# A change to a kernel

A Trainium2 kernel in raw Bass. Each change is traced through the code before it is run; then its result is given, and at the end why.

## The inputs

From the reference program:

~~~python
D_MODEL = 1024
BATCH = 1
SEQ = 1024
DEPTH = 2
DEC_BATCH = 1
DEC_SEQ = 32
PAST_LEN = 1024
CHUNK = 64
QBLOCK = 128
D_MIX = D_MODEL
M_HEADS = 8
M_DK = 64
M_DV = 64
M_WIDTH = M_HEADS * M_DV
A_HEADS = 8
NOPE_DIM = 64
ROPE_DIM = 32
V_DIM = 64
A_WIDTH = A_HEADS * V_DIM
Q_RANK = 256
KV_RANK = 256
ROPE_THETA = 10000.0
D_FF = -(-8 * D_MODEL // (3 * 256)) * 256
RMS_EPS = 1e-6
F_BIAS_INIT = 3.0
ATTN_SCALE = (NOPE_DIM + ROPE_DIM) ** -0.5
IN_SIZES = (M_HEADS * M_DK, M_HEADS * M_DK, M_WIDTH, M_WIDTH, 2 * M_HEADS, Q_RANK, KV_RANK, ROPE_DIM)
D_IN = 2 * M_HEADS * M_DK + 2 * M_WIDTH + 2 * M_HEADS + Q_RANK + KV_RANK + ROPE_DIM
kernel_name = "hymba_mlstm_mla_streaming_step"
_drawn_inputs = setup_inputs
def setup_inputs(seed: int = 0) -> dict:
    key = jax.random.key(seed)
    ks = jax.random.split(key, 24)
    f32 = jnp.float32
    def nrm(k, shape, scale):
        return jax.random.normal(k, shape, f32) * scale
    def gain(k, shape):
        return 1.0 + 0.05 * jax.random.normal(k, shape, f32)
    b_gates = jnp.concatenate([nrm(ks[8], (DEPTH, M_HEADS), 0.1),
                               F_BIAS_INIT + nrm(ks[9], (DEPTH, M_HEADS), 0.5)], axis=-1)
    return {
        "x_prompt": nrm(ks[0], (BATCH, SEQ, D_MODEL), 1.0),
        "x_sample": nrm(ks[1], (DEC_BATCH, DEC_SEQ, D_MODEL), 1.0),
        "cache_ckv": nrm(ks[2], (DEPTH, DEC_BATCH, PAST_LEN, KV_RANK), 1.0),
        "cache_krope": nrm(ks[3], (DEPTH, DEC_BATCH, PAST_LEN, ROPE_DIM), 1.0),
        "state_mlstm_C": nrm(ks[4], (DEPTH, DEC_BATCH, M_HEADS, M_DK, M_DV), 0.5),
        "state_mlstm_n": nrm(ks[5], (DEPTH, DEC_BATCH, M_HEADS, M_DK), 0.5),
        "state_mlstm_m": nrm(ks[6], (DEPTH, DEC_BATCH, M_HEADS), 1.0),
        "g_pre_mix": gain(ks[10], (DEPTH, D_MODEL)),
        "g_post_mix": gain(ks[11], (DEPTH, D_MODEL)),
        "g_pre_ffn": gain(ks[12], (DEPTH, D_MODEL)),
        "g_post_ffn": gain(ks[13], (DEPTH, D_MODEL)),
        "w_in": nrm(ks[7], (DEPTH, D_MODEL, D_IN), D_MODEL ** -0.5),
        "b_gates": b_gates,
        "g_mlstm_head": gain(ks[14], (DEPTH, M_WIDTH)),
        "g_q_norm": gain(ks[15], (DEPTH, Q_RANK)),
        "w_uq": nrm(ks[16], (DEPTH, Q_RANK, A_HEADS * (NOPE_DIM + ROPE_DIM)), Q_RANK ** -0.5),
        "g_kv_norm": gain(ks[17], (DEPTH, KV_RANK)),
        "w_ukv": nrm(ks[18], (DEPTH, KV_RANK, A_HEADS * (NOPE_DIM + V_DIM)), KV_RANK ** -0.5),
        "w_out": nrm(ks[19], (DEPTH, D_MIX, D_MODEL), D_MIX ** -0.5),
        "w_ffn_in": nrm(ks[20], (DEPTH, D_MODEL, 2 * D_FF), D_MODEL ** -0.5),
        "w_ffn_out": nrm(ks[21], (DEPTH, D_FF, D_MODEL), D_FF ** -0.5),
    }
def setup_inputs(seed=0):
    import zlib
    import numpy as np
    out = dict(_drawn_inputs(seed))
    spreads = {}
    factors = {'g_q_norm': 4.183}
    for name, (base, spread) in spreads.items():
        noise = np.random.default_rng([zlib.crc32(name.encode()), seed]).standard_normal(out[name].shape)
        drawn = base * np.exp(spread * noise) if base else spread * noise
        out[name] = jnp.asarray(drawn.astype(out[name].dtype))
    for name, factor in factors.items():
        out[name] = (out[name] * factor).astype(out[name].dtype)
    return out
~~~

## The kernel

This version passes the check below. Parts that the changes do not touch are left out, as marked.

~~~python
from contextlib import ExitStack
import concourse.bass as bass
from concourse import mybir
F32 = mybir.dt.float32
F32R = mybir.dt.float32r
ALU = mybir.AluOpType
ACT = mybir.ActivationFunctionType
AX = mybir.AxisListType.X
P = 128
D = 1024
KT = D // P
SEQ, DEC, PAST = 1024, 32, 1024
T = SEQ + DEC
NG = 3
TG = T // NG
LAYERS = 2
HEADS, HD = 8, 64
PAIRS = HEADS // 2
ROPE = 32
RANK = 256
DFF = 2816
FT = DFF // P
FG = FT // 2
CH = 9
TP = CH * P
CG = 3
KEYS = T + PAST
HB = HD + 1
SLAB = 1024
BANK = 512
# ... lines 31 to 35 left out
RAW_PAIRS, RAW_LATENT, RAW_UQ, RAW_UKV, RAW_OUT, RAW_FFN = (1, 0), (9, 8), (11, 10), (12, 11), (13, 12), (17, 16)
RAW_USES, RAW_PLAIN = (50, 49), 48
SLAB_PAIRS, SLAB_LATENT, SLAB_UQ, SLAB_OUT, SLAB_FFN = (0, 0), (8, 8), (10, 10), (11, 11), (14, 14)
SPLIT_USES = (36, 36, 23, 1, 1)
FFN_STEPS = ((1, 14), (2, 1), (0, 15), (1, 15), (2, 2), (0, 16))
FFN_LAST = ((1, 34), (2, 21), (0, 35), (1, 35), (2, 22))
SET_PAIRS, SET_OUT, SET_FFN = 0, (20, 1), (23, 4)
SET_USES = (85, 66)
# ... lines 44 to 46 left out
OUT_WHOLE = KT - 2
# ... lines 48 to 51 left out
BLOCKS = [(_kt, _kt * P, 512) for _kt in range(4)] + [(_kt, max(512, _kt * P), SEQ) for _kt in range(8)]
NB, NHALF = len(BLOCKS), 4
MAX_BLOCKS = [(_i, _k, min(_k + BANK, (_i + 1) * P)) for _i in range(SEQ // P) for _k in range(0, (_i + 1) * P, BANK)]
NM = len(MAX_BLOCKS)
def encoder_step(nc, a, o):
    with ExitStack() as ctx:
        base = -(-nc.sbuf_base // 32) * 32
        room = (nc.sbuf_usable_end - base) // 32 * 32
        ctx.enter_context(nc.sbuf_tensor("arena", [P, room // 4], F32))
        place = [0]
        def home(name, col, cols, dt=F32, rows=P):
            return nc.alloc_sbuf_tensor_at(name, [rows, cols], dt, offset=base + 4 * col)
# ... lines 64 to 68 left out
        def sem(name):
            return ctx.enter_context(nc.semaphore(name))
        X = sb("residual", KT * T)
        Y = sb("branch", KT * T)
        STAGE = place[0]
        HH, HL = sb("act_hi", KT * T, F32R), sb("act_lo", KT * T, F32R)
        RH, RL = sb("small_hi", 3 * SLAB + 64, F32R), sb("small_lo", 3 * SLAB + 64, F32R)
        RAW = sb("slab_raw", 2 * SLAB)
        SH, SL = sb("slab_hi", 2 * SLAB, F32R), sb("slab_lo", 2 * SLAB, F32R)
        W2 = sb("work", 2 * T)
        SS = sb("sum_squares", T)
        RS = sb("rstd", T)
        N4COL = place[0]
        N4 = sb("gates_by_token", CH * 32)
        UCOL = place[0]
        UROW = sb("b_minus_m", TP, rows=8)
        TRIG = home("trig", UCOL, T)[64:128, :]
        IDN = sb("identity", P)
# ... lines 87 to 96 left out
        SMALL = sb("small", 64)
# ... lines 98 to 100 left out
        PS = ctx.enter_context(nc.psum_tensor("acc", [P, 8 * BANK], F32))
        x_spill = nc.dram_tensor("x_spill", [P, KT * T], F32, kind="Internal").ap()
        def bank(b, w, rows=(0, P), off=0):
            return PS[rows[0]:rows[1], b * BANK + off:b * BANK + off + w]
        def pset(s, rows=(0, P)):
            return PS[rows[0]:rows[1], 3 * s * BANK:3 * (s + 1) * BANK].rearrange("p (n c) -> p n c", n=3)[:, :, 0:TG]
        def by(ap, n):
            return ap.rearrange("p (n c) -> p n c", n=n)
        def slab_parts(slot, c0, c1):
            if slot >= 2:
                at = (2 * T, 0, SLAB)[slot - 2]
                return RH[:, at + c0:at + c1], RL[:, at + c0:at + c1]
            return SH[:, slot * SLAB + c0:slot * SLAB + c1], SL[:, slot * SLAB + c0:slot * SLAB + c1]
        def xt(k):
            return X[:, k * T:(k + 1) * T]
        def yt(k):
            return Y[:, k * T:(k + 1) * T]
# ... lines 118 to 125 left out
        def gain(layer, which, k):
            at = (layer * 4 + which) * KT + k
# ... lines 128 to 133 left out
        def cs(c, rows=(0, P), cols=(0, 2 * HB)):
# ... lines 135 to 151 left out
        KH = [home(f"k_hi{i}", c + 2 * SEQ, SEQ, F32R) for i, c in enumerate((HEAD0, HEAD1))]
        KL = [home(f"k_lo{i}", c + 3 * SEQ, SEQ, F32R) for i, c in enumerate((HEAD0, HEAD1))]
        NAT, QA = home("latent_rows", HEAD1, CH * 288), home("sample_absorbed", HEAD1 + CH * 288, 512)
        OCH, OCL = home("sample_latent_hi", HEAD1 + CH * 288, 512, F32R), home("sample_latent_lo", HEAD1 + CH * 288 + 512, 512, F32R)
        W0 = STAGE + 16 * T
        WKH, WKL = home("w_ukv_hi", W0, 2 * SLAB, F32R), home("w_ukv_lo", W0 + 2 * SLAB, 2 * SLAB, F32R)
        CN = home("cache_ckv_rows", W0 + 4 * SLAB, 2048)
# ... lines 159 to 161 left out
        IDR, CMR = home("identity_r", W0 + TP + 8, P, F32R), home("causal_r", W0 + TP + 8 + P, P, F32R)
        CT = Y[:, 4 * T:6 * T]
        PTT = Y[:, 4 * T:4 * T + 2048]
        QS, PT9 = home("sample_q", N4COL, 256), home("sample_p_new", N4COL, 256)
        KRF = Y[64:96, 6 * T:6 * T + KEYS]
        KRRAW = 7 * T
        VN = X[:, 0:8 * 768]
        QF = X[0:96, 6144:6144 + SEQ]
        KF = X[0:64, 7168:7168 + SEQ], W2[0:64, T:T + SEQ]
        WUKT = W2[0:64, 0:2048]
        PR = [SS[:, 0:BANK], SS[:, BANK:2 * BANK], RS[:, 0:BANK], RS[:, BANK:2 * BANK]]
        const_loaded, x_loaded = sem("const_loaded"), [sem(f"x_loaded{i}") for i in range(5)]
        first_loaded, gain_loaded = sem("first_loaded"), sem("gain_loaded")
        raw_landed = [sem("raw_landed0"), sem("raw_landed1")]
        gate_raw_landed, uq_landed = sem("gate_raw_landed"), [sem("uq_landed0"), sem("uq_landed1")]
        raw_free = [sem("raw_free0"), sem("raw_free1")]
# ... lines 178 to 185 left out
        sum_part, sum_added, sum_sq, ss_added = sem("sum_part"), sem("sum_added"), sem("sum_square"), sem("ss_added")
# ... lines 187 to 201 left out
        mout_done = sem("mout_done")
        cache_loaded, rows_known = sem("cache_loaded"), sem("rows_known")
# ... lines 204 to 210 stand in the diff
        qf_ready, qhi_ready, q_split = sem("qf_ready"), sem("qhi_ready"), sem("q_split")
        k_proj, kf_ready, khi_ready, k_split = sem("k_proj"), sem("kf_ready"), sem("khi_ready"), sem("k_split")
        v_proj, v_even, v_odd, v_ones = sem("v_proj"), sem("v_even_taken"), sem("v_odd_taken"), sem("v_ones")
        smax_ready, smax_taken, max_ready = sem("smax_ready"), sem("smax_taken"), sem("max_ready")
        m_turned, m_ready = sem("m_turned"), sem("m_ready")
        s_ready, p_exp, pv_done = sem("s_ready"), sem("p_exp"), sem("pv_done")
        rden_ready, prompt_out = sem("rden_ready"), sem("prompt_out")
        sq_proj, sq_nope, sq_rope = sem("sample_q_proj"), sem("sample_q_nope"), sem("sample_q_rope")
        absorbed, qa_ready = sem("sample_absorbed"), sem("sample_qa_ready")
        ss_scores, ss_max, ss_exp, ss_probs = sem("sample_scores"), sem("sample_max"), sem("sample_exp"), sem("sample_probs")
        ss_turned, pt_first, pt_second = sem("sample_turned"), sem("sample_pt_first"), sem("sample_pt_second")
        ss_mixed, oc_hi, oc_lo, ss_wide, attn_out = sem("sample_mixed"), sem("sample_oc_hi"), sem("sample_oc_lo"), sem("sample_wide"), sem("attn_out")
        mix_hi, mix_ready = sem("mix_hi"), sem("mix_ready")
        ff_ready = sem("ff_ready")
# ... lines 225 to 337 left out
        def _(pool):
# ... lines 339 to 341 left out
            def split(l, slot, use, landed, count, to=None, to_use=None):
# ... lines 343 to 345 left out
                raw = RAW[:, slot * SLAB:(slot + 1) * SLAB]
# ... lines 347 to 353 left out
            for l in range(LAYERS):
# ... lines 355 to 368 left out
                pool.wait_ge(lat_ready, l * 4 + 2)
                pool.wait_ge(kr_full, l + 1)
# ... lines 371 to 377 stand in the diff
                        pool.drain()
                        pool.tensor_tensor(lo, raw, hi, ALU.subtract)
                    pool.drain().then_inc(wkv_ready, 1)
                chunk = lambda t, half: t[96:112].rearrange("p (i s t) -> p i s t", s=2, t=64)[:, :, half]
                places = IDN[96:112, 96:104].unsqueeze(2).broadcast_to([16, 8, 64])
                column = lambda c: RC[96:112, c:c + 1].unsqueeze(2).broadcast_to([16, 8, 64])
                def constant_rows(i):
                    pool.tensor_tensor(chunk(KH[i], 0), column(0), column(0), ALU.mult)
                    pool.tensor_tensor(chunk(KH[i], 1), places, column(0), ALU.add)
                    if i == 0:
                        for k in range(2):
# ... lines 389 to 394 stand in the diff
                    pool.wait_ge(krope_hi, l * 2 + i + 1)
                    pool.tensor_tensor(KL[i][64:96], KRF[:, 0:SEQ], KH[i][64:96], ALU.subtract)
                    pool.drain().then_inc(rows_set, 1)
                def lo_parts(h):
                    hd = l * HEADS + h
                    pool.wait_ge(qhi_ready, hd + 1)
                    pool.tensor_tensor(QL[h % 2][0:96], QF, QH[h % 2][0:96], ALU.subtract).then_inc(q_split, 1)
# ... lines 402 to 427 left out
                with pool.Fori(0, FG - 1) as g:
                    for i in range(6):
                        slot = (i + 1) % 2
                        to, use = FFN_STEPS[i]
# ... lines 432 to 436 left out
        def _(pe):
            def three(out, wh, wl, xh, xl, first, last):
                pe.matmul(out, wh, xh, start=first, stop=False)
                pe.matmul(out, wl, xh, start=False, stop=False)
                return pe.matmul(out, wh, xl, start=False, stop=last)
            def wait_slab(l, slot, use):
                pe.wait_ge(slab_ready[slot], l * SPLIT_USES[slot] + use + 1)
            def wait_set(l, s, use):
                pe.wait_ge(emptied[s], l * SET_USES[s] + use + 1)
            def product_step(l, slot, slot_use, s, set_use, k, frees=()):
# ... lines 447 to 450 left out
                wh, wl = slab_parts(slot, k * P, (k + 1) * P)
# ... lines 452 to 474 left out
            def side_by_side(l, z, n, slabs):
                for k in range(KT):
# ... lines 477 to 479 left out
                    for s, (slot, use) in enumerate(slabs):
                        if n == 0 and k == 0:
                            wait_slab(l, slot, use)
                        wh, wl = slab_parts(slot, k * P, (k + 1) * P)
# ... lines 484 to 521 left out
            for l in range(LAYERS):
# ... lines 523 to 622 left out
                def latent_squares(i):
                    for j in range(2):
                        pe.wait_ge(csq_ready, l * 4 + 2 * i + j + 1)
                        for n in range(NG):
                            mm = pe.matmul(bank(n, TG), ONES[:, :], LSQ[2 * i + j][:, n * TG:(n + 1) * TG], start=j == 0, stop=j == 1)
# ... lines 628 to 630 left out
                latent_squares(0)
                pe.wait_ge(kr_full, l + 1)
# ... lines 633 to 649 stand in the diff
                            w, x = slice(k * SLAB + h * P, k * SLAB + (h + 1) * P), slice(k * T + n * BANK, k * T + (n + 1) * BANK)
                            mm = three(bank(n, BANK), SH[:, w], SL[:, w], CQH[:, x], CQL[:, x], k == 0, k == 1)
                    mm.then_inc(q_proj, 1)
# ... lines 653 to 664 stand in the diff
                        i, k0, k1 = MAX_BLOCKS[j]
                        if j >= len(banks):
                            pe.wait_ge(smax_taken, hd * NM + j - len(banks) + 1)
                        pe.matmul(bank(banks[j % len(banks)], k1 - k0), QH[i2][0:MROWS, i * P:(i + 1) * P], KH[i2][0:MROWS, k0:k1], start=True, stop=True)                          .then_inc(smax_ready, 1)
                def turn_max(h, b):
                    pe.wait_ge(max_ready, l * HEADS + h + 1)
                    pe.transpose(bank(b, P, (0, 16)), MAXT[:, :], IDN[:, :]).then_inc(m_turned, 1)
                pe.wait_ge(rs_ready, l * NORMS + 2)
                pe.wait_ge(lat_ready, l * 4 + 2)
# ... lines 674 to 687 stand in the diff
                        pe.wait_ge(nat_staged, l * CH + c - 3)
# ... lines 689 to 701 stand in the diff
                    if kt >= 4:
                        pe.wait_ge((v_even, v_odd)[kt % 2], l * 4 + (kt - 4) // 2 + 1)
                    else:
                        pe.wait_ge(nat_staged, l * CH + (9 if kt == 0 else kt + 5))
                    for k in range(2):
                        t, w = slice(k * T + kt * P, k * T + (kt + 1) * P), slice(k * SLAB + 512, (k + 1) * SLAB)
                        pe.matmul(bank(b, BANK), CKH[:, t], WKH[:, w], start=k == 0, stop=False)
# ... lines 709 to 717 stand in the diff
                for e in range(2):
                    if e == 0:
# ... lines 720 to 723 left out
                    for n in range(NG):
                        out = bank(3 * (1 - e) + n, TG)
# ... lines 726 to 763 stand in the diff
                    if b == 0:
# ... lines 765 to 770 stand in the diff
                    three(bank(3 + b % 3, q1 - q0), KH[i2][0:KROWS, k], KL[i2][0:KROWS, k], QH[i2][0:KROWS, q], QL[i2][0:KROWS, q], True, True)                        .then_inc(s_ready, 1)
                def mixed(h, b):
                    hd = l * HEADS + h
                    kt, q0, q1 = BLOCKS[b]
                    if b == 0 and h == 0:
                        pe.wait_ge(attn_out, l + 1)
                        pe.wait_ge(v_ones, l + 1)
                    elif b == 0:
                        pe.wait_ge(prompt_out, hd * 2 - 1)
                    elif b == NHALF and h:
                        pe.wait_ge(prompt_out, hd * 2)
                    pe.wait_ge(p_exp, hd * NB + b + 1)
# ... lines 783 to 792 stand in the diff
                            pe.wait_ge(q_rope, l * HEADS + n + 1)
                            k_pair(n // 2)
                        if n < HEADS and 6 <= b < 12:
                            if b == 6:
# ... lines 797 to 803 stand in the diff
                        if b >= 2:
                            mixed(h, b - 2)
                    if n < HEADS:
                        pe.wait_ge(smax_taken, (l * HEADS + n + 1) * NM)
# ... lines 808 to 814 left out
                def out_group(n, i):
# ... lines 816 to 818 left out
                    for k in range(KT):
                        wh, wl = slab_parts(3 + i, k * P, (k + 1) * P)
# ... lines 821 to 851 left out
                def inner(step, s, set_use, frees, ready=None):
                    slot, use = step
                    product(l, slot, use, s, set_use, frees, ready).then_inc(tile_done, 1)
                def outer(g, slots, s0, set_uses, frees):
# ... lines 856 to 858 left out
                    for m in range(KT):
                        s = (s0 + m) % 2
                        wait_set(l, s, set_uses[s] + m // 2)
                        for j in range(2):
                            wh, wl = slab_parts(slots[j][0], m * P, (m + 1) * P)
# ... lines 864 to 882 left out
                n6 = 6 * (FG - 1)
                inner(FFN_LAST[1], 0, s0 + 1 + n6, (1,))
# ... lines 885 to 903 stand in the diff
                    if n == 0:
                        pe.wait_ge(ss_added, l + 1)
                        mm = pe.matmul(bank(6, TG), ONES[:, :], group(SS, n), start=True, stop=True)
# ... lines 907 to 943 left out
        def _(act):
# ... lines 945 to 992 left out
            def take_in(c):
                act.wait_ge(in_turned, c + 1)
                b = (6, 1)[c % 2]
                src = PS[:, b * BANK:(b + 2) * BANK].rearrange("p (k c) -> p k c", k=KT)
# ... lines 997 to 1032 left out
            for l in range(LAYERS):
# ... lines 1034 to 1115 left out
                def cache_half(kt, b):
                    act.wait_ge(cache_turned, l * 2 + kt + 1)
                    act.activation(CT[:, kt * T + DEC:(kt + 1) * T], PS[:, b * BANK:b * BANK + PAST], ACT.Copy).then_inc(cache_taken, 1)
                def latent_hi(i):
                    for j in range(2):
                        act.wait_ge(lat_scaled, l * 4 + 2 * i + j + 1)
                        act.activation((CQH, CKH)[i][:, j * T:(j + 1) * T], X[:, (2 * i + j) * T:(2 * i + j + 1) * T], ACT.Copy).then_inc(lat_hi, 1)
                cache_half(0, 3)
                latent_hi(0)
# ... lines 1125 to 1132 stand in the diff
                    act.wait_ge(q_proj, hd + 1)
                    if h:
                        act.wait_ge(q_split, hd)
                    act.activation(QF[0:64], PS[0:64, 0:SEQ], ACT.Copy).then_inc(q_nope, 1)
                def q_hi_part(h):
                    act.drain()
                    act.wait_ge(qf_ready, l * HEADS + h + 1)
                    act.activation(QH[h % 2][0:96], QF, ACT.Copy).then_inc(qhi_ready, 1)
                def k_hi_part(h):
# ... lines 1142 to 1156 stand in the diff
                act.dma_start(o["new_ckv_prompt"][one, 0, :, :].rearrange("l (c t) e -> t (l c) e", t=P), rows[:, :, 0:RANK]).then_inc(nat_stored, 16)
                act.dma_start(o["new_krope_prompt"][one, 0, :, :].rearrange("l (c t) e -> t (l c) e", t=P), rows[:, :, RANK:288]).then_inc(nat_stored, 16)
                act.dma_start(o["new_ckv_sample"][one, 0, :, :].rearrange("l t c -> (l t) c"), NAT[0:DEC, last:last + RANK]).then_inc(nat_stored, 16)
                act.dma_start(o["new_krope_sample"][one, 0, :, :].rearrange("l t c -> (l t) c"), NAT[0:DEC, last + RANK:last + 288]).then_inc(nat_stored, 16)
                v4 = VN.rearrange("p (t j c) -> p t j c", t=8, j=PAIRS)
                act.wait_ge(lat_ready, l * 4 + 4)
                act.wait_ge(new_taken, l + 1)
                for kt in range(0, 8, 2):
                    act.wait_ge(v_proj, l * 8 + kt + 1)
# ... lines 1166 to 1180 stand in the diff
                    d0, o0 = (64, 0) if h % 2 == 0 else (0, 64)
                    t = W2[o0:o0 + 64, e * BANK:(e + 1) * BANK]
# ... lines 1183 to 1188 stand in the diff
                        kt, q0, q1 = BLOCKS[b]
                        act.wait_ge(s_ready, hd * NB + b + 1)
                        if h or b >= 4:
                            act.wait_ge(pv_done, hd * NB + b - 3)
# ... lines 1193 to 1197 left out
                        if n == 1 and b == 3:
                            act.wait_ge(attn_out, l + 1)
                            act.wait_ge(nat_stored, (l + 1) * 64)
                            act.activation(KH[1][64:96], KRF[:, 0:SEQ], ACT.Copy).then_inc(krope_hi, 1)
                        if n < HEADS and b == 3:
                            q_hi_part(n)
                        if n < HEADS and b == 4:
# ... lines 1205 to 1216 stand in the diff
                        act.wait_ge(sq_added, l * OUT_WHOLE + m - 1)
                    act.activation(W2[:, (m % 2) * T:(m % 2 + 1) * T], yt(m), ACT.Square).then_inc(sq_ready, 1)
                def out_square(n, i):
                    act.wait_ge(out_part, l * 6 + 2 * n + i + 1)
                    act.activation(part(Y, KT - 2 + i, n), bank(3 * i + n, TG), ACT.Square).then_inc(out_sq, 1)
# ... lines 1222 to 1324 left out
        def _(dve):
# ... lines 1326 to 1407 left out
            for l in range(LAYERS):
# ... lines 1409 to 1571 left out
                def k_parts(p):
                    dve.wait_ge(k_proj, l * PAIRS + p + 1)
                    if p:
                        dve.wait_ge(k_split, l * HEADS + 2 * p)
                    for e in range(2):
                        dve.tensor_copy(KF[e], PS[64 * e:64 * e + 64, 0:SEQ]).then_inc(kf_ready, 1)
                def max_parts(h, j0, j1, banks):
                    for j in range(j0, j1):
                        i, k0, k1 = MAX_BLOCKS[j]
                        col = MAXT[:, 8 + i:9 + i] if k0 == 0 else SMALL[:, 26 + i:27 + i]
                        dve.wait_ge(smax_ready, (l * HEADS + h) * NM + j + 1)
                        dve.tensor_reduce(col, bank(banks[j % len(banks)], k1 - k0), AX, ALU.max).then_inc(smax_taken, 1)
# ... lines 1584 to 1586 left out
                def max_rows(h, b):
                    dve.wait_ge(m_turned, l * HEADS + h + 1)
                    dve.tensor_tensor(by(QH[h % 2][96:112], 8), bank(b, P, (0, 16)).unsqueeze(1).broadcast_to([16, 8, P]),
                                      DM[:, :].unsqueeze(2).broadcast_to([16, 8, P]), ALU.mult).then_inc(m_ready, 1)
                dve.wait_ge(state_stored, (l + 1) * PAIRS * 128 + 16)
# ... lines 1592 to 1594 left out
                heads = lambda t: t.rearrange("p (h t) -> p h t", h=HEADS)
                dve.tensor_tensor(heads(W2[64:128, T:T + 256]), heads(bank(2, 256, (64, 128))), TRIG[:, SEQ:T].unsqueeze(1).broadcast_to([64, HEADS, DEC]), ALU.mult)
# ... lines 1597 to 1628 stand in the diff
                dve.wait_ge(ss_wide, l + 1)
                for e in range(2):
                    r = slice(64 * e, 64 * e + 64)
                    move = dve.tensor_copy(Y[r, 4 * T:8 * T].rearrange("p (j t) -> p j t", j=PAIRS)[:, :, SEQ:T],
                                           bank(6, 256, (64 * e, 64 * e + 64)).rearrange("p (j e t) -> p j e t", j=PAIRS, e=2)[:, :, e])
                move.then_inc(attn_out, 1)
                def finish(h, e):
                    dve.wait_ge(rden_ready, (l * HEADS + h) * 2 + e + 1)
# ... lines 1637 to 1642 stand in the diff
                        q_rope_part(n)
                    if h:
                        finish(h - 1, 1)
                    if n < HEADS:
# ... lines 1647 to 1661 stand in the diff
                    dve.wait_ge(tile_done, l * TILES + TILE_OUT + m + 1)
                    dve.tensor_copy(by(yt(m), 3), pset(m % 2)).then_inc(emptied[m % 2], 1)
                    add_square(l, m, m % 2)
# ... lines 1665 to 1759 left out
    half = ROPE // 2
# ... lines 1761 to 1795 left out
~~~

## The check

Each version is built for the chip and then run in the instruction-level simulator with its race detector on. The run must end, and the outputs must be finite and agree with the reference within bounds. A version can fail by a data race, a semaphore race, a deadlock, NaN or inf, wrong values, a read of memory that it has not written, or a refusal by the build. The simulator fills memory that was never written with NaN and refuses most reads of bytes that still belong to an earlier tile. The race detector takes semaphore waits and drains, with what follows from them, as order. Queue order serves between TensorE's matmuls and transposes, except in the row-tile case below; on another engine it does not order a compute instruction's write after an earlier compute instruction's read, whatever the distance. It also counts as data races, when nothing orders them, two engines on one PSUM bank and 32-partition quadrant, reads included; two matmuls from different row tiles of one tiling mode into one bank and quadrant; and two Pool instructions in which different Q7 cores both read or both write the same 16 partitions, the cores being counted from each operand's start partition. A wait on an engine's compute instruction covers its earlier compute instructions. Most reads of SBUF or PSUM bytes last written under another tensor's name are refused, padding included.

## Change 1, to the kernel above

~~~diff
--- before.py
+++ after.py
@@ -204,7 +204,7 @@
         lat_scaled, lat_hi, lat_ready = sem("lat_scaled"), sem("lat_hi"), sem("lat_ready")
         cache_turned, cache_taken, new_taken = sem("cache_turned"), sem("cache_taken"), sem("new_taken")
         kr_mul, kr_turned, kr_full = sem("kr_mul"), sem("kr_turned"), sem("kr_full")
-        krope_hi, rows_set = sem("krope_hi"), sem("rows_set")
+        krope_hi, rows_known_hi, rows_set = sem("krope_hi"), sem("constant_rows_hi"), sem("rows_set")
         nat_turned, nat_staged, nat_stored = sem("nat_turned"), sem("nat_staged"), sem("nat_stored")
         wkv_ready, wuk_turned, wuk_taken = sem("wkv_ready"), sem("wuk_turned"), sem("wuk_taken")
         q_proj, q_nope, q_rope = sem("q_proj"), sem("q_nope_taken"), sem("q_rope_taken")
@@ -371,7 +371,8 @@
                 wide = lambda t: t.rearrange("p (s h c) -> p s h c", s=2, h=HEADS)
                 for k in range(2):
                     pool.wait_ge(raw_landed[k], (l * RAW_PLAIN + RAW_UKV[k] - (2 - k) + 1) * 16)
-                    for e in range(2):
+                for e in range(2):
+                    for k in range(2):
                         raw = RAW[:, k * SLAB:(k + 1) * SLAB].rearrange("p (h s c) -> p s h c", s=2, h=HEADS)[:, e]
                         hi, lo = wide(WKH[:, k * SLAB:(k + 1) * SLAB])[:, e], wide(WKL[:, k * SLAB:(k + 1) * SLAB])[:, e]
                         pool.tensor_tensor(hi, raw, ONES[:, 0:1].unsqueeze(2).broadcast_to([P, HEADS, HD]), ALU.mult)
@@ -389,6 +390,7 @@
                             pool.drain().then_inc(raw_free[k], 1)
                     pool.tensor_tensor(chunk(QH[i], 0), places, column(1), ALU.mult)
                     pool.tensor_tensor(chunk(QH[i], 1), column(2), column(2), ALU.mult)
+                    pool.drain().then_inc(rows_known_hi, 1)
                     pool.memset(KL[i][96:112].bitcast(F32), 0.0)
                     pool.memset(QL[i][96:112].bitcast(F32), 0.0)
                     pool.drain()
@@ -633,17 +635,6 @@
                 cache_half(1, 5)
                 pe.wait_ge(rs_ready, l * NORMS + 1)
                 latent_squares(1)
-                pe.wait_ge(cache_taken, (l + 1) * 2)
-                for k in range(2):
-                    pe.wait_ge(raw_landed[k], (l * RAW_PLAIN + RAW_UKV[k] - (2 - k) + 1) * 16)
-                for j in range(2 * HEADS):
-                    h, k = j // 2, j % 2
-                    out, src = PS[0:64, 3 * BANK + j * P:3 * BANK + (j + 1) * P], RAW[:, k * SLAB + h * P:k * SLAB + h * P + 64]
-                    if j == 0:
-                        pe.matmul(out, src, IDN[:, :], start=True, stop=True)
-                    else:
-                        mm = pe.transpose(out, src, IDN[:, :])
-                mm.then_inc(wuk_turned, 1)
                 def q_head(h):
                     for n in range(2):
                         for k in range(2):
@@ -653,12 +644,15 @@
                     if h == HEADS - 1:
                         pe.drain().then_inc(slab_free[0], 1)
                         pe.drain().then_inc(slab_free[1], 1)
-                def k_pair(p):
+                def k_pair(p, between=None):
                     for n in range(2):
                         for k in range(2):
                             w, x = slice(k * SLAB + p * P, k * SLAB + (p + 1) * P), slice(k * T + n * BANK, k * T + (n + 1) * BANK)
                             mm = three(bank(n, BANK), WKH[:, w], WKL[:, w], CKH[:, x], CKL[:, x], k == 0, k == 1)
-                    mm.then_inc(k_proj, 1)
+                            if n == k == 1:
+                                mm.then_inc(k_proj, 1)
+                            if between is not None:
+                                between(2 * n + k)
                 def max_blocks(h, j0, j1, banks):
                     hd, i2 = l * HEADS + h, h % 2
                     for j in range(j0, j1):
@@ -674,14 +668,22 @@
                 wait_slab(l, 0, SLAB_UQ[0])
                 wait_slab(l, 1, SLAB_UQ[1])
                 q_head(0)
+                pe.wait_ge(cache_taken, (l + 1) * 2)
+                for k in range(2):
+                    pe.wait_ge(raw_landed[k], (l * RAW_PLAIN + RAW_UKV[k] - (2 - k) + 1) * 16)
                 for h in range(HEADS):
                     for k in range(2):
+                        j = 2 * h + k
+                        out, raw = PS[0:64, 3 * BANK + j * P:3 * BANK + (j + 1) * P], RAW[:, k * SLAB + h * P:k * SLAB + h * P + 64]
+                        if j == 0:
+                            pe.matmul(out, raw, IDN[:, :], start=True, stop=True)
+                        else:
+                            turned = pe.transpose(out, raw, IDN[:, :])
                         w, x = slice(k * SLAB + h * P, k * SLAB + (h + 1) * P), slice(k * T + SEQ, k * T + T)
                         mm = three(bank(2, DEC, off=h * DEC), SH[:, w], SL[:, w], CQH[:, x], CQL[:, x], k == 0, k == 1)
+                turned.then_inc(wuk_turned, 1)
                 mm.then_inc(sq_proj, 1)
-                pe.wait_ge(lat_scaled, l * 4 + 4)
-                pe.wait_ge(wuk_taken, l + 1)
-                for c in range(CH):
+                def latent_rows(c):
                     w = P if c < CH - 1 else DEC
                     b = 3 + c % 4
                     if c >= 4:
@@ -689,13 +691,19 @@
                     for j in range(2):
                         pe.transpose(bank(b, P, (0, w), j * P), X[:, (2 + j) * T + c * P:(2 + j) * T + c * P + w], IDN[:, :])
                     pe.transpose(bank(b, ROPE, (0, w), 2 * P), KRF[:, c * P:c * P + w], IDN[64:96, 64:96]).then_inc(nat_turned, 1)
+                def rows_between(i):
+                    if i == 0:
+                        pe.wait_ge(wuk_taken, l + 1)
+                        latent_rows(0)
+                    else:
+                        for c in ((1, 2), (3, 4, 5), (6, 7, 8))[i - 1]:
+                            latent_rows(c)
+                pe.wait_ge(lat_ready, l * 4 + 4)
+                pe.wait_ge(wkv_ready, l * 2 + 1)
+                pe.wait_ge(q_nope, l * HEADS + 1)
+                pe.wait_ge(q_rope, l * HEADS + 1)
+                k_pair(0, rows_between)
                 pe.wait_ge(sq_nope, l + 1)
-                for h in range(HEADS):
-                    for k in range(2):
-                        mm = pe.matmul(bank(7, DEC, off=k * 256 + h * DEC), WUKT[:, (2 * h + k) * P:(2 * h + k + 1) * P],
-                                       QS[0:64, h * DEC:(h + 1) * DEC], start=True, stop=True)
-                mm.then_inc(absorbed, 1)
-                pe.wait_ge(lat_ready, l * 4 + 4)
                 pe.wait_ge(wkv_ready, (l + 1) * 2)
                 for kt in range(8):
                     b = 3 + kt % 4
@@ -709,9 +717,10 @@
                         pe.matmul(bank(b, BANK), CKL[:, t], WKH[:, w], start=False, stop=False)
                         mm = pe.matmul(bank(b, BANK), CKH[:, t], WKL[:, w], start=False, stop=k == 1)
                     mm.then_inc(v_proj, 1)
-                pe.wait_ge(q_nope, l * HEADS + 1)
-                pe.wait_ge(q_rope, l * HEADS + 1)
-                k_pair(0)
+                    for k in range(2):
+                        mm = pe.matmul(bank(7, DEC, off=k * 256 + kt * DEC), WUKT[:, (2 * kt + k) * P:(2 * kt + k + 1) * P],
+                                       QS[0:64, kt * DEC:(kt + 1) * DEC], start=True, stop=True)
+                mm.then_inc(absorbed, 1)
                 pe.wait_ge(qa_ready, l + 1)
                 pe.wait_ge(sq_rope, l + 1)
                 pe.wait_ge(new_taken, l + 1)
@@ -726,38 +735,38 @@
                         for k in range(2):
                             pe.matmul(out, QA[:, k * 256 + e * P:k * 256 + (e + 1) * P], CT[:, k * T + n * TG:k * T + (n + 1) * TG], start=k == 0, stop=False)
                         mm = pe.matmul(out, QS[64:96, e * P:(e + 1) * P], KRF[:, SEQ + n * TG:SEQ + (n + 1) * TG], start=False, stop=True)
-                    mm.then_inc(ss_scores, 1)
-                pe.wait_ge(qhi_ready, l * HEADS + 1)
-                pe.wait_ge(khi_ready, l * HEADS + 1)
-                pe.wait_ge(rows_set, l * 2 + 1)
-                max_blocks(0, 0, NM, (6, 7))
-                for e in range(2):
+                        if n == NG - 1:
+                            mm.then_inc(ss_scores, 1)
+                        if e == n == 0:
+                            pe.wait_ge(qhi_ready, l * HEADS + 1)
+                            pe.wait_ge(khi_ready, l * HEADS + 1)
+                            pe.wait_ge(krope_hi, l * 2 + 1)
+                            pe.wait_ge(rows_known_hi, l * 2 + 1)
+                        j = 2 * (3 * e + n)
+                        max_blocks(0, j, j + 2, (6, 7))
+                def turn_probs(e):
                     pe.wait_ge(ss_probs, l * 2 + e + 1)
                     src = (SS, RS)[e]
-                    at = 3 * (1 - e) * BANK
                     for t in range(8):
-                        pe.transpose(PS[:, at + t * P:at + (t + 1) * P], src[:, DEC + t * P:DEC + (t + 1) * P], IDN[:, :])
-                    pe.transpose(PS[0:DEC, at + SEQ:at + SEQ + P], src[:, 0:DEC], IDN[:, :]).then_inc(ss_turned, 1)
+                        pe.transpose(PS[:, 3 * BANK + t * P:3 * BANK + (t + 1) * P], src[:, DEC + t * P:DEC + (t + 1) * P], IDN[:, :])
+                    pe.transpose(PS[0:DEC, 3 * BANK + SEQ:3 * BANK + SEQ + P], src[:, 0:DEC], IDN[:, :]).then_inc(ss_turned, 1)
+                def mix_sample(e):
+                    for k in range(2):
+                        for t in range(9):
+                            w = P if t < 8 else DEC
+                            rows = CN[:, t * 256 + k * P:t * 256 + (k + 1) * P] if t < 8 else NAT[0:DEC, 8 * 288 + k * P:8 * 288 + (k + 1) * P]
+                            probs = PTT[:, t * 256 + e * P:t * 256 + (e + 1) * P] if t < 8 else PT9[0:DEC, e * P:(e + 1) * P]
+                            mm = pe.matmul(bank(7, P, off=k * 256 + e * P), rows, probs, start=t == 0, stop=t == 8)
+                    mm.then_inc(ss_mixed, 1)
+                turn_probs(0)
                 pe.wait_ge(smax_taken, (l * HEADS + 1) * NM)
                 turn_max(0, 6)
                 pe.wait_ge(pt_first, l + 1)
+                mix_sample(0)
+                turn_probs(1)
+                q_head(1)
                 pe.wait_ge(pt_second, l + 1)
-                for k in range(2):
-                    for t in range(9):
-                        w = P if t < 8 else DEC
-                        rows = CN[:, t * 256 + k * P:t * 256 + (k + 1) * P] if t < 8 else NAT[0:DEC, 8 * 288 + k * P:8 * 288 + (k + 1) * P]
-                        mm = pe.matmul(bank(7, 256, off=k * 256), rows, PTT[:, t * 256:(t + 1) * 256] if t < 8 else PT9[0:DEC, :],
-                                       start=t == 0, stop=t == 8)
-                mm.then_inc(ss_mixed, 1)
-                q_head(1)
-                pe.wait_ge(oc_hi, l + 1)
-                pe.wait_ge(oc_lo, l + 1)
-                pe.wait_ge(m_ready, l * HEADS + 1)
-                for p in range(PAIRS):
-                    for k in range(2):
-                        w, x = slice(k * SLAB + 512 + p * P, k * SLAB + 512 + (p + 1) * P), slice(k * 256 + p * 64, k * 256 + (p + 1) * 64)
-                        mm = three(bank(6, 64, off=p * 64), WKH[:, w], WKL[:, w], OCH[:, x], OCL[:, x], k == 0, k == 1)
-                mm.then_inc(ss_wide, 1)
+                mix_sample(1)
                 def scores(h, b):
                     hd, i2 = l * HEADS + h, h % 2
                     kt, q0, q1 = BLOCKS[b]
@@ -765,6 +774,8 @@
                         pe.wait_ge(m_ready, hd + 1)
                         pe.wait_ge(q_split, hd + 1)
                         pe.wait_ge(k_split, hd + 1)
+                    if h < 2 and b == 0:
+                        pe.wait_ge(rows_set, l * 2 + h + 1)
                     if h or b >= 3:
                         pe.wait_ge(p_exp, hd * NB + b - 2)
                     k, q = slice(kt * P, (kt + 1) * P), slice(q0, q1)
@@ -783,10 +794,19 @@
                     v = kt * 768 + h // 2 * 192 + h % 2 * 64
                     pe.matmul(PS[:, 6 * BANK + q0:6 * BANK + q1], VN[:, v:v + P], PR[b % 4][:, 0:q1 - q0], start=kt == 0,
                               stop=kt == (3 if b < NHALF else 7)).then_inc(pv_done, 1)
+                for b in range(3):
+                    scores(0, b)
+                pe.wait_ge(oc_hi, l + 1)
+                pe.wait_ge(oc_lo, l + 1)
+                for p in range(PAIRS):
+                    for k in range(2):
+                        w, x = slice(k * SLAB + 512 + p * P, k * SLAB + 512 + (p + 1) * P), slice(k * 256 + p * 64, k * 256 + (p + 1) * 64)
+                        mm = three(bank(6, 64, off=p * 64), WKH[:, w], WKL[:, w], OCH[:, x], OCL[:, x], k == 0, k == 1)
+                mm.then_inc(ss_wide, 1)
                 for h in range(HEADS):
                     n = h + 1
                     for b in range(NB + 2):
-                        if b < NB:
+                        if b < NB and (h or b >= 3):
                             scores(h, b)
                         if n < HEADS and b == 3 and n % 2 == 0:
                             pe.wait_ge(q_nope, l * HEADS + n + 1)
@@ -797,7 +817,8 @@
                                 pe.wait_ge(qhi_ready, l * HEADS + n + 1)
                                 pe.wait_ge(khi_ready, l * HEADS + n + 1)
                                 if n == 1:
-                                    pe.wait_ge(rows_set, l * 2 + 2)
+                                    pe.wait_ge(krope_hi, l * 2 + 2)
+                                    pe.wait_ge(rows_known_hi, l * 2 + 2)
                                 if n % 2 == 0:
                                     pe.wait_ge(kf_ready, l * HEADS + n + 2)
                             max_blocks(n, 2 * (b - 6), 2 * (b - 5), (0, 1, 2))
@@ -885,19 +906,25 @@
                 inner(FFN_LAST[2], 1, s1 + 1 + n6, (2,))
                 def sum_group(n, m0, m1):
                     slots = FFN_LAST[3:5]
+                    def half(m, j):
+                        wh, wl = slab_parts(slots[j][0], m * P, (m + 1) * P)
+                        x = slice(j * T + n * TG, j * T + (n + 1) * TG)
+                        return three(bank((n * KT + m) % 6, TG), wh, wl, RH[:, x], RL[:, x], j == 0, j == 1)
                     if n == 0 and m0 == 0:
-                        for slot, use in slots:
-                            wait_slab(l, slot, use)
-                        pe.wait_ge(ff_ready, (l * FG + FG) * 2)
+                        for j in range(2):
+                            wait_slab(l, *slots[j])
+                            pe.wait_ge(ff_ready, (l * FG + FG) * 2 - 1 + j)
+                            for m in range(6):
+                                mm = half(m, j)
+                                if j:
+                                    mm.then_inc(sum_part, 1)
+                        m0 = 6
                     for m in range(m0, m1):
                         i = n * KT + m
                         if i >= 6:
                             pe.wait_ge(sum_added, l * 24 + i - 5)
-                        for j in range(2):
-                            wh, wl = slab_parts(slots[j][0], m * P, (m + 1) * P)
-                            x = slice(j * T + n * TG, j * T + (n + 1) * TG)
-                            mm = three(bank(i % 6, TG), wh, wl, RH[:, x], RL[:, x], j == 0, j == 1)
-                        mm.then_inc(sum_part, 1)
+                        half(m, 0)
+                        half(m, 1).then_inc(sum_part, 1)
                 def sum_squares(n):
                     if n:
                         pe.wait_ge(post_rs, (2 * l + 1) * 3 + n)
@@ -1125,8 +1152,6 @@
                 rstd(l, 1, RANK, LRS[1])
                 cache_half(1, 5)
                 latent_hi(1)
-                act.wait_ge(wuk_turned, l + 1)
-                act.activation(WUKT, PS[0:64, 3 * BANK:7 * BANK], ACT.Copy).then_inc(wuk_taken, 1)
                 act.wait_ge(state_stored, (l + 1) * PAIRS * 128 + 16)
                 def q_nope_part(h):
                     hd = l * HEADS + h
@@ -1142,15 +1167,21 @@
                     act.wait_ge(kf_ready, l * HEADS + h + 1)
                     act.activation(KH[h % 2][0:64], KF[h % 2], ACT.Copy).then_inc(khi_ready, 1)
                 q_nope_part(0)
+                act.wait_ge(kr_full, l + 1)
+                act.activation(KH[0][64:96], KRF[:, 0:SEQ], ACT.Copy).then_inc(krope_hi, 1)
+                act.wait_ge(wuk_turned, l + 1)
+                act.activation(WUKT, PS[0:64, 3 * BANK:7 * BANK], ACT.Copy).then_inc(wuk_taken, 1)
                 act.wait_ge(sq_proj, l + 1)
                 act.activation(QS[0:64, :], bank(2, 256, (0, 64)), ACT.Copy).then_inc(sq_nope, 1)
-                act.wait_ge(kr_full, l + 1)
-                act.activation(KH[0][64:96], KRF[:, 0:SEQ], ACT.Copy).then_inc(krope_hi, 1)
-                for c in range(CH):
+                def stage_rows(c):
                     w = P if c < CH - 1 else DEC
                     act.wait_ge(nat_turned, l * CH + c + 1)
                     act.activation(NAT[0:w, c * 288:(c + 1) * 288], bank(3 + c % 4, 288, (0, w)), ACT.Copy).then_inc(nat_staged, 1)
+                stage_rows(0)
                 q_hi_part(0)
+                for c in range(1, CH):
+                    stage_rows(c)
+                k_hi_part(0)
                 act.wait_ge(nat_staged, (l + 1) * CH)
                 rows = NAT[:, 0:(CH - 1) * 288].rearrange("p (c e) -> p c e", c=CH - 1)
                 last = (CH - 1) * 288
@@ -1166,15 +1197,14 @@
                     src = bank(3 + kt % 4, BANK).rearrange("p (j e c) -> p j e c", j=PAIRS, e=2)
                     act.activation(v4[:, kt, :, 0:64], src[:, :, 0], ACT.Copy)
                     act.activation(v4[:, kt, :, 128:192], src[:, :, 1], ACT.Copy).then_inc(v_even, 1)
-                k_hi_part(0)
                 for e in range(2):
                     act.wait_ge(ss_max, l * 2 + e + 1)
                     act.activation(by((SS, RS)[e][:, 0:T], 3), pset(1 - e), ACT.Exp, bias=SMALL[:, 22 + e:23 + e], scale=SCALE,
                                    accum_out=SMALL[:, 24 + e:25 + e]).then_inc(ss_exp, 1)
                 act.wait_ge(ss_turned, l * 2 + 2)
-                act.activation(PTT.rearrange("p (t c) -> p t c", t=8)[:, :, P:2 * P], by(PS[:, 0:SEQ], 8), ACT.Copy)
-                act.activation(PT9[0:DEC, P:2 * P], bank(2, P, (0, DEC)), ACT.Copy).then_inc(pt_second, 1)
-                act.wait_ge(ss_mixed, l + 1)
+                act.activation(PTT.rearrange("p (t c) -> p t c", t=8)[:, :, P:2 * P], by(PS[:, 3 * BANK:3 * BANK + SEQ], 8), ACT.Copy)
+                act.activation(PT9[0:DEC, P:2 * P], bank(5, P, (0, DEC)), ACT.Copy).then_inc(pt_second, 1)
+                act.wait_ge(ss_mixed, (l + 1) * 2)
                 act.activation(OCH[:, :], bank(7, 512), ACT.Copy).then_inc(oc_hi, 1)
                 def finish(h, e):
                     act.wait_ge(pv_done, (l * HEADS + h) * NB + (NB if e else NHALF))
@@ -1183,6 +1213,8 @@
                     act.activation(t, bank(6 + e, BANK, (d0, d0 + 64)), ACT.Ln)
                     act.drain()
                     act.activation(t, t, ACT.Exp, scale=-1.0).then_inc(rden_ready, 1)
+                def mix_hi_part(k):
+                    act.activation(HH[:, k * T:(k + 1) * T], yt(k), ACT.Copy).then_inc(mix_hi, 1)
                 for h in range(HEADS):
                     hd, n = l * HEADS + h, h + 1
                     for b in range(NB):
@@ -1205,12 +1237,18 @@
                             k_hi_part(n)
                         if b == 7:
                             finish(h, 0)
+                        if n == HEADS and 2 <= b < 7:
+                            if b == 2:
+                                act.wait_ge(attn_out, l + 1)
+                                act.wait_ge(prompt_out, (l * HEADS + HEADS - 2) * 2)
+                            mix_hi_part(b - 2)
+                        if n == HEADS and 8 <= b < 10:
+                            act.wait_ge(prompt_out, (l * HEADS + HEADS - 2) * 2)
+                            mix_hi_part(b - 3)
                 finish(HEADS - 1, 1)
-                act.wait_ge(attn_out, l + 1)
                 act.wait_ge(prompt_out, (l + 1) * HEADS * 2)
+                mix_hi_part(KT - 1)
                 act.dma_start(X[:, :], x_spill).then_inc(x_back, 16)
-                for k in range(KT):
-                    act.activation(HH[:, k * T:(k + 1) * T], yt(k), ACT.Copy).then_inc(mix_hi, 1)
                 for m in range(OUT_WHOLE):
                     act.wait_ge(emptied[m % 2], l * SET_USES[m % 2] + SET_OUT[m % 2] + m // 2 + 2)
                     if m >= 2:
@@ -1597,32 +1635,39 @@
                 dve.drain()
                 dve.tensor_tensor(QS[64:96, :], W2[64:96, T:T + 256], W2[96:128, T:T + 256], ALU.add).then_inc(sq_rope, 1)
                 dve.drain()
-                dve.wait_ge(absorbed, l + 1)
-                dve.tensor_copy(QA[:, :], bank(7, 512)).then_inc(qa_ready, 1)
                 v4 = VN.rearrange("p (t j c) -> p t j c", t=8, j=PAIRS)
+                k_parts(0)
                 dve.wait_ge(nat_turned, (l + 1) * CH)
                 for kt in range(1, 8, 2):
                     dve.wait_ge(v_proj, l * 8 + kt + 1)
                     src = bank(3 + kt % 4, BANK).rearrange("p (j e c) -> p j e c", j=PAIRS, e=2)
                     dve.tensor_copy(v4[:, kt, :, 0:64], src[:, :, 0])
                     dve.tensor_copy(v4[:, kt, :, 128:192], src[:, :, 1]).then_inc(v_odd, 1)
-                k_parts(0)
-                for e in range(2):
+                dve.wait_ge(absorbed, l + 1)
+                dve.tensor_copy(QA[:, :], bank(7, 512)).then_inc(qa_ready, 1)
+                def sample_max(e):
                     dve.wait_ge(ss_scores, l * 2 + e + 1)
                     dve.tensor_reduce(SMALL[:, 20 + e:21 + e], pset(1 - e), mybir.AxisListType.XY, ALU.max)
                     dve.drain()
                     dve.tensor_scalar(SMALL[:, 22 + e:23 + e], SMALL[:, 20 + e:21 + e], -SCALE, None, ALU.mult).then_inc(ss_max, 1)
-                for e in range(2):
+                def sample_probs(e):
                     dve.wait_ge(ss_exp, l * 2 + e + 1)
-                    dve.reciprocal(SMALL[:, 26 + e:27 + e], SMALL[:, 24 + e:25 + e])
+                    dve.reciprocal(SMALL[:, 36 + e:37 + e], SMALL[:, 24 + e:25 + e])
                     dve.drain()
                     p = (SS, RS)[e][:, 0:T]
-                    dve.tensor_scalar(p, p, SMALL[:, 26 + e:27 + e], None, ALU.mult).then_inc(ss_probs, 1)
-                max_parts(0, 0, NM, (6, 7))
+                    dve.tensor_scalar(p, p, SMALL[:, 36 + e:37 + e], None, ALU.mult).then_inc(ss_probs, 1)
+                max_parts(0, 0, 4, (6, 7))
+                sample_max(0)
+                max_parts(0, 4, 8, (6, 7))
+                sample_probs(0)
+                max_parts(0, 8, 10, (6, 7))
+                sample_max(1)
+                max_parts(0, 10, NM, (6, 7))
                 max_whole()
                 dve.wait_ge(ss_turned, l * 2 + 1)
                 dve.tensor_copy(PTT.rearrange("p (t c) -> p t c", t=8)[:, :, 0:P], by(PS[:, 3 * BANK:3 * BANK + SEQ], 8))
                 dve.tensor_copy(PT9[0:DEC, 0:P], bank(5, P, (0, DEC))).then_inc(pt_first, 1)
+                sample_probs(1)
                 max_rows(0, 6)
                 dve.wait_ge(oc_hi, l + 1)
                 dve.tensor_tensor(OCL[:, :], bank(7, 512), OCH[:, :], ALU.subtract).then_inc(oc_lo, 1)
@@ -1637,6 +1682,9 @@
                     r = slice(64 * (h % 2), 64 * (h % 2) + 64)
                     at = (4 + h // 2) * T + e * BANK
                     dve.tensor_tensor(Y[r, at:at + BANK], PS[r, (6 + e) * BANK:(7 + e) * BANK], W2[r, e * BANK:(e + 1) * BANK], ALU.mult).then_inc(prompt_out, 1)
+                def mix_lo_part(k):
+                    dve.wait_ge(mix_hi, l * KT + k + 1)
+                    dve.tensor_tensor(HL[:, k * T:(k + 1) * T], yt(k), HH[:, k * T:(k + 1) * T], ALU.subtract).then_inc(mix_ready, 1)
                 for h in range(HEADS):
                     n = h + 1
                     if n < HEADS:
@@ -1647,15 +1695,17 @@
                         if n % 2 == 0:
                             k_parts(n // 2)
                         max_parts(n, 0, 6, (0, 1, 2))
+                    else:
+                        for k in range(3):
+                            mix_lo_part(k)
                     finish(h, 0)
                     if n < HEADS:
                         max_parts(n, 6, NM, (0, 1, 2))
                         max_whole()
                         max_rows(n, 2)
                 finish(HEADS - 1, 1)
-                for k in range(KT):
-                    dve.wait_ge(mix_hi, l * KT + k + 1)
-                    dve.tensor_tensor(HL[:, k * T:(k + 1) * T], yt(k), HH[:, k * T:(k + 1) * T], ALU.subtract).then_inc(mix_ready, 1)
+                for k in range(3, KT):
+                    mix_lo_part(k)
                 dve.memset(SS[:, :], 0.0)
                 dve.drain()
                 for m in range(OUT_WHOLE):
~~~

### Trace

1. The hunks in order:
- New semaphore `rows_known_hi`.
- Pool splits w_ukv with `e` outside and `k` inside, and drains into `rows_known_hi` after the high constant rows of KH/QH.
- PE: the w_uk transposes (banks 3 to 6) move from before `q_head(0)` into the sample-q loop (bank 2).
- `k_pair` gains `between`. `k_pair(0)` (banks 0, 1) moves ahead of the v projection and encloses the nine latent row turns (banks 3 to 6).
- The absorbed products (bank 7, reading WUKT and QS) move into the v loop.
- Sample scores interleave with head 0's max blocks (banks 6, 7). Both probability turns use banks 3 to 5. The mix is done per `e`, and three scores precede `ss_wide`.
- The final FFN group accumulates six banks with `j` outside.
- ACT: the WUKT copy, krope copy, row staging and `k_hi_part(0)` are reordered, and the mix high parts move into the head loop.
- DVE: `k_parts(0)` moves ahead of the v copies and of the `absorbed` wait. The reciprocal goes to SMALL 36/37. Max, sample and mix-low work is interleaved.

2. w_ukv split: `pool.drain().then_inc(wkv_ready, 1)` sits in the `e` loop, so each layer gives 2. Count `l*2+1` means the e=0 halves are done for both k. `k_pair(0)` reads WKH columns 0:128 of each slab, in the e=0 half, and waits `wkv_ready` at `l * 2 + 1`. The v loop reads 512 onwards and waits `(l + 1) * 2`. Both counts match.

3. w_uk transposes: j runs 0..15 into columns 3*512 to 3*512+2048, banks 3 to 6. Sample q goes to bank 2 and `q_head(0)` to 0 and 1, so no bank is shared. ACT copies after `wuk_turned`, and `rows_between(0)` waits `wuk_taken` before latent row 0 reuses bank 3. The `cache_taken` wait moved along with the block. This closes.

4. Latent rows: trips are 0 / 1,2 / 3,4,5 / 6,7,8, nine in all. Row c=4 reuses bank 3 under `nat_staged` at `l*CH + 1`; c=8 waits 5. ACT stages row 0, then runs `q_hi_part(0)`, then stages the rest. `q_hi_part(0)` needs `qf_ready`, which depends on `q_head(0)` and not on `k_pair`. No cycle shows here.

5. Max interleave: there are 4 + 8 = 12 blocks, and j = 0, 2, 4, 6, 8, 10 covers them in twos. DVE takes 0..3, sample max 0, 4..7, probs 0, 8..9, sample max 1, 10..11. PE needs `smax_taken` 3 and 4 before blocks 4 and 5, and DVE has given 4 by then. Block 6 needs 5, which DVE gives after sample max 0. `ss_scores` 2 comes before block 10, when DVE waits for it. No deadlock. `qa_ready` follows all v_odd copies on DVE, so banks 6 and 7 are free.

6. WUKT's life is checked because its reader and a DVE writer both moved. The homes are `WUKT = W2[0:64, 0:2048]` and `KF = X[0:64, 7168:7168 + SEQ], W2[0:64, T:T + SEQ]`. With T = 1056, KF[1] is W2[0:64, 1056:2080]. It shares rows 0 to 63, columns 1056 to 2047, with WUKT. In the old order DVE ran `dve.wait_ge(absorbed, l + 1)` before `k_parts(0)`, so every reader of WUKT had finished.

7. In the new order DVE runs `k_parts(0)` first. Its waits are `k_proj` at `l * PAIRS + 1` and, since p = 0, nothing else. `k_proj` is incremented at n = k = 1 of `k_pair(0)`. On PE the WUKT reads come later, in the v loop: `WUKT[:, (2 * kt + k) * P:(2 * kt + k + 1) * P]`. Could a wait hold the KF[1] copy behind them? The DVE code up to that copy has none.

8. The read columns are: kt=0 reads 0:256, kt=3 reads 768:1024, kt=4 reads 1024:1280, kt=7 reads 1792:2048. Overlap starts at kt=4, columns 1056:1280.

9. Is the kt=4 read at least ordered after the KF[1] write? PE at kt=4 waits `v_even` at `l*4 + 1`. ACT gives that after the kt=0 v copy, behind `k_hi_part(0)`, which waits `kf_ready` at `l * HEADS + 1`. That count comes from the e=0 copy into X. The e=1 copy, the one into W2, gives count 2. The earlier PE waits on `sq_nope`, `wkv_ready` and `nat_staged` lead to ACT and Pool work that does not need count 2. So the DVE write of W2[0:64, 1056:2080] and the PE read of columns 1056:1280 have no order in either direction.

10. At kt=5 PE waits `v_odd` at `l*4 + 1`, issued by DVE after both KF copies. The reads at kt=5, 6 and 7 are therefore ordered after the overwrite. They take head 1's key projection in place of w_uk for heads 5 to 7, so QA would be wrong even with lucky timing. The Trainium skill's overview says engines run in parallel, synchronise only through semaphores, and that unsynchronised access to the same memory is a real hazard. The kt=4 pair is that case.

11. Remaining places. Both turns in banks 3 to 5: `turn_probs(1)` follows `pt_first`, and `pt_first` is incremented after both DVE reads. `mix_sample(0)` writes half columns of bank 7 after DVE's last max reads; ACT's read waits for `ss_mixed` 2. `scores(0, 0..2)` write banks 3 to 5 after `pt_second`. Reads of SMALL 36/37 elsewhere lie in lines left out. The FFN group keeps six distinct banks, and i=6 waits `sum_added` 1. The mix high parts for pairs below the last wait `prompt_out` 14, and k=7 waits all 16. Nothing here fails earlier.

12. Weighing: the first conflict met is between DVE's KF[1] copy and PE's WUKT read for kt=4, which no semaphore orders. The stale-weight reads at kt=5 to 7 are certain, but appear only as wrong values in the final comparison. The race detector should report the unordered pair first, in layer 0.

Verdict before the run: it fails with a data race (chance of passing: 3 in 100).

### Result

The version failed with a data race.

~~~text
RaceCondition: Single-core race (core 0)
READ(work_58) without proper synchronization with prior op WRITE(work_58) which is DVE instruction #312, but this READ is only synchronized with DVE instructions through #311.
Prior Instruction I-13580 : DVE TensorCopy out=[dt.float32@work_58_set+1056:[[2112, 64], [1, 1024]]] in=[dt.float32@acc_set+262144:[[4096, 64], [1, 1024]]]  update:S[kf_ready]++1
Current Instruction I-3623 :  PE Matmult out=[dt.float32@acc_set+3712:[[4096, 128], [1, 32]]] in=[dt.float32@sample_q_106_set+128:[[256, 64], [1, 32]], dt.float32@work_58_set+1024:[[2112, 64], [1, 128]]] start_tensor_calc=True stop_tensor_calc=True tile_size=(64, 128) tile_position=(0, 0) 
~~~

## Trying a fix

Steps 6 to 9 found this fault. The written `work_58` range 1056:2080 is `KF[1]`, DVE instruction #312; PE's I-3623 reads `WUKT` columns 1024:1152 at kt=4. The repair here holds only that copy behind `absorbed`.

~~~diff
--- before.py
+++ after.py
@@ -1608,9 +1608,9 @@
                         dve.wait_ge(q_split, hd)
                     dve.tensor_tensor(QF[64:96], W2[64:96, T:T + SEQ], W2[96:128, T:T + SEQ], ALU.add).then_inc(qf_ready, 1)
-                def k_parts(p):
+                def k_parts(p, ends=(0, 1)):
                     dve.wait_ge(k_proj, l * PAIRS + p + 1)
                     if p:
                         dve.wait_ge(k_split, l * HEADS + 2 * p)
-                    for e in range(2):
+                    for e in ends:
                         dve.tensor_copy(KF[e], PS[64 * e:64 * e + 64, 0:SEQ]).then_inc(kf_ready, 1)
                 def max_parts(h, j0, j1, banks):
@@ -1637,5 +1637,5 @@
                 dve.drain()
                 v4 = VN.rearrange("p (t j c) -> p t j c", t=8, j=PAIRS)
-                k_parts(0)
+                k_parts(0, (0,))
                 dve.wait_ge(nat_turned, (l + 1) * CH)
                 for kt in range(1, 8, 2):
@@ -1645,4 +1645,5 @@
                     dve.tensor_copy(v4[:, kt, :, 128:192], src[:, :, 1]).then_inc(v_odd, 1)
                 dve.wait_ge(absorbed, l + 1)
+                k_parts(0, (1,))
                 dve.tensor_copy(QA[:, :], bank(7, 512)).then_inc(qa_ready, 1)
                 def sample_max(e):
~~~

`absorbed` covers every `WUKT` read, while `KF[0]` still frees ACT early, and the v copies precede the new wait, so no cycle arises. The `kf_ready` counts stay the same. A hidden fault may remain: the final FFN sum now opens all six banks at one `ff_ready` below the last, perhaps while the last inner products are still being read. Chance of passing: 66 in 100.

The patched version failed with a data race.

~~~text
PsumBankConflict: PSUM bank conflict (core 0): PE WRITE(acc) and the earlier Activation READ(acc) both use PSUM bank 0, partitions 0-31, and nothing orders them: the earlier instruction is Activation instruction #470 and engine PE is only synchronized with Activation instructions through #469. Two engines may not access one 2048-byte PSUM bank within the same 32-partition quadrant at the same time, reads included and whether or not their bytes overlap (here partitions 0-127 on Activation and 0-127 on PE): the bank is one single-ported RAM per partition and the hardware does not arbitrate. On trn2 the NEFF runs to completion and NRT reports TRAINIUM_NC_ERROR_TYPE_PSUM_COLLISION (NRT_EXEC_COMPLETED_WITH_ERR, code 1004), a colliding read can return corrupted data and a colliding Activation or DVE write is mostly dropped; measured for every pairing of a PE write, an Activation read or write and a DVE read or write in one block, clean across quadrants and across banks. Order the two with a semaphore wait, or put them on different banks. (neuron-cc's scheduler fences such pairs, in a pass 
~~~

### A second try, on top of the first

The first fault is gone; one that it hid now shows. ACT #470 reads bank 0 on partitions 0-127 while PE, synchronised only through #469, writes it. `q_head(1)` is ordered after the sample exp, so the pair is likely in `sum_group`. There the change starts j=0 at `ff_ready` `(l * FG + FG) * 2 - 1`, one less than before. That count shows the first operand ready, but not the banks empty: `inner(FFN_LAST[1], 0, ...)` and `inner(FFN_LAST[2], 1, ...)` have just filled sets 0 and 1, banks 0 to 5. The repair has to wait for their evacuation. The last uses are 23+1+60=84 and 4+1+60=65, likely with `s0`, `s1` from `SET_FFN`, so the next use index is `SET_USES[s]`, 85 and 66. Waiting per set keeps the early j=0 start; restoring the full `ff_ready` wait would undo it.

~~~diff
--- before.py
+++ after.py
@@ -916,4 +916,6 @@
                             pe.wait_ge(ff_ready, (l * FG + FG) * 2 - 1 + j)
                             for m in range(6):
+                                if j == 0 and m % 3 == 0:
+                                    wait_set(l, m // 3, SET_USES[m // 3])
                                 mm = half(m, j)
                                 if j:
~~~

`wait_set` with 85 and 66 waits for counts 86 and 67 in layer 0, which the last evacuations should reach: one initial increment plus one per use. Both sets are then free before banks 0 and 3 are written. The risk is a deadlock if a left-out last evacuation omits its increment, or another hidden race behind this one. Chance of passing: 77 in 100.

The patched version passed the check.

The pass shows that the two patches together order both reported pairs and that counts 86 and 67 are reached; it was not run on a chip. The two patches cure the two faults. The first gives up one part of the early `k_parts(0)`: the `KF[1]` copy now follows the v copies and `absorbed`. The second holds the j=0 products for banks 3 to 5 behind the evacuation of `inner(FFN_LAST[2], 1, ...)`, so how much of their early start remains rests on left-out lines. The cause in try 2 guessed at left-out ACT lines, and its "likely in `sum_group`" fits, since only that place was patched between the two runs.

## Why change 1 failed

A buffer that shares columns with another may be overwritten only after its last reader. Before the change, the `absorbed` wait ahead of `k_parts(0)` gave that order.

For the second fault, operand readiness does not free a PSUM bank. Before the change, the full `ff_ready` wait stood ahead of all six banks, and likely implied their evacuation.

A chip would be harmed (not run). The code orders the reads at kt=5 to 7 after the overwrite, and the Trainium skill's overview calls unsynchronised access to the same memory a real hazard.

The trace in hindsight. The forecast before the run was right. Steps 6 to 9 decided it: the shared columns, the moved `absorbed` wait, and `kf_ready` count 1 against 2.

Step 11 is false in "for pairs below the last wait `prompt_out` 14". The code waits `(l * HEADS + HEADS - 2) * 2`, which is 12 in layer 0 and 28 in layer 1. Twelve is what heads 0 to 5 give, so the buffers are still covered.

Step 11 also closes the FFN group on distinct banks and the `sum_added` wait for i=6. It does not test whether those banks had been emptied once the first `ff_ready` wait was lowered by one. The first try's run then met a PSUM conflict, and the patched version, whose only further edit is a `wait_set` at that place, passed. The step should not have closed it.

Step 11 leaves the SMALL 36/37 readers to left-out lines; no run reported them. Step 10's wrong values at kt=5 to 7 follow from the code, but no run shows them.

To carry over. When a change moves both a buffer's readers and another engine's write past a wait, compute the column ranges of every alias of that buffer. Then check that the writer still waits for the last reader; here, at kt=4, neither waited for the other, since the reader's waits reached only the first of two copies. When a wait is lowered, ask also which banks or buffers the old count had freed.
